# A change to a kernel

A Trainium2 kernel in raw Bass. Each change is traced through the code before it is run; then its result is given, and at the end why.

## The inputs

From the reference program:

~~~python
D_MODEL = 1024
BATCH = 1
SEQ = 512
DEPTH = 1
MEM_LEN = 256
HEAD_DIM = 64
CHUNK = 128
A_GROUPS = 4
A_WIDTH = D_MODEL // 2
A_GROUP_W = A_WIDTH // A_GROUPS
SWA_HEADS = 4
SWA_KV_HEADS = 2
SWA_WIDTH = SWA_HEADS * HEAD_DIM
SWA_KV_WIDTH = SWA_KV_HEADS * HEAD_DIM
WINDOW = 128
MEM_HEADS = 4
MEM_WIDTH = MEM_HEADS * HEAD_DIM
MIX_WIDTH = A_WIDTH + SWA_WIDTH + MEM_WIDTH
IN_WIDTH = 2 * A_WIDTH + SWA_WIDTH + 2 * SWA_KV_WIDTH + MEM_WIDTH + MIX_WIDTH
N_BUCKETS = 32
MAX_DISTANCE = 128
EPS = 1e-6
NEG = -1e30
CHUNK_2 = 64
Q_BLOCK = 128
N_HEADS = 16
N_KV_HEADS = 4
ROPE_DIM = HEAD_DIM // 4
ROPE_THETA = 500000.0
IDX_HEADS = 8
IDX_DIM = 64
TOPK_MAX = 256
SSD_D_INNER = 2 * D_MODEL
SSD_HEAD_DIM = 64
SSD_HEADS = SSD_D_INNER // SSD_HEAD_DIM
SSD_GROUPS = 4
SSD_STATE = 128
SSD_CONV = 4
SSD_XBC = SSD_D_INNER + 2 * SSD_GROUPS * SSD_STATE
N_EXPERT_GROUPS = 4
EXPERTS_PER_GROUP = 8
EXPERT_TOPK = 2
EXPERT_HIDDEN = 256
Q_W = N_HEADS * HEAD_DIM
IN_PROJ_W = sum(SPLITS)
def setup_inputs(seed=0):
    out = dict(first_inputs(seed))
    for name, value in second_inputs(seed + 1).items():
        if name != "x":
            out[name + "_2"] = value
    return out
def setup_inputs(seed=0):
    import zlib
    import numpy as np
    out = dict(_drawn_inputs(seed))
    spreads = {}
    factors = {'mem_norm_g': 4.134,
     'v_norm_b': 4.674,
     'attn_sinks': 4.891,
     'attn_norm_2': 2.69,
     'q_norm_2': 8.0,
     'k_norm_2': 7.108,
     'idx_k_norm_2': 5.445,
     'conv_b_2': 2.752,
     'ssd_norm_2': 3.827,
     'ffn_norm_2': 2.819,
     'b_route_group_2': 4.547,
     'b_route_expert_2': 5.974,
     'd_skip_2': 2.997}
    for name, (base, spread) in spreads.items():
        noise = np.random.default_rng([zlib.crc32(name.encode()), seed]).standard_normal(out[name].shape)
        drawn = base * np.exp(spread * noise) if base else spread * noise
        out[name] = __import__('jax').numpy.asarray(drawn.astype(out[name].dtype))
    for name, factor in factors.items():
        out[name] = (out[name] * factor).astype(out[name].dtype)
    return out
~~~

## The kernel

This version passes the check below. Parts that the changes do not touch are left out, as marked.

~~~python
from contextlib import ExitStack, contextmanager
import numpy as np
import concourse.bass as bass
from concourse import mybir
F32 = mybir.dt.float32
F32R = mybir.dt.float32r
ALU = mybir.AluOpType
ACT = mybir.ActivationFunctionType
AX = mybir.AxisListType
P = 128
S = 512
D = 1024
TT = S // P
KC = D // P
HALF = KC // 2
EPS = 1e-6
NEG = -1e30
MEM = 256
HD = 64
A_U, A_V, SQKV, MQ, Z1 = 0, 512, 1024, 1536, 1792
Q2, KV2, IQ2, IK2, Z2, XBC2, DT2, GA2, GB2 = 0, 1024, 1536, 2048, 2120, 4168, 7240, 7272, 8296
SMALL = 104
# ... lines 23 to 29 left out
class Turns:
    def __init__(self, eng, full, free):
        self.eng, self.full, self.free = eng, full, free
        self.k, self.off, self.half = 0, 0, 0
# ... lines 34 to 42 left out
    def see(self):
        s = self.k % 2
        self.k += 1
        self.eng.wait_ge(self.full, self.off + self.k)
        return s
    def skip(self, n=1):
        self.k += n
# ... lines 50 to 93 left out
def program(nc, d, out):
    w1, w2 = d["w_in"][0], d["w_in_2"][0]
    x1_dram = nc.dram_tensor("x1_scratch", [S, D], F32, kind="Internal").ap()
# ... lines 97 to 102 stand in the diff
            return ctx.enter_context(nc.sbuf_tensor(name, shape, dt))
        def sem(name):
            return ctx.enter_context(nc.semaphore(name))
# ... lines 106 to 108 left out
        unit = sb("unit", [P, 1])
# ... lines 110 to 117 left out
        st = sb("st", [P, 10, 64])
        top = sb("top", [P, 2, 8])
        sm = sb("sm", [P, 6, 4, 4])
        ps = [ctx.enter_context(nc.psum_tensor(f"ps{i}", [P, 4, 512], F32)) for i in range(2)]
# ... lines 122 to 124 left out
        def at(name, kib, shape, dt=F32):
            size = int(np.prod(shape[1:])) * 4
            assert kib * 1024 + size <= ARENA * 1024, name
            return nc.alloc_sbuf_tensor_at(name, shape, dt, offset=base + int(kib * 1024))
        xres = at("xres", 0, [P, TT, D])
        hi = at("hi", 118, [P, KC, S], F32R)
        lo = at("lo", 134, [P, KC, S], F32R)
        stage = at("stage", 150, [P, 2, HALF, 512])
        w_hi, w_lo = at("w_hi", 166, [P, 2, HALF, 512], F32R), at("w_lo", 182, [P, 2, HALF, 512], F32R)
        xn = at("xn", 16, [P, TT, D])
# ... lines 135 to 149 left out
        bias, bias_r = at("bias", 106, [P, 4, 256]), at("bias_r", 110, [P, 4, 256])
        yt1 = at("yt1", 114, [P, 2, 256])
        junk1 = at("junk1", 116, [P, 512])
        sg = at("sg", 0, [P, KC, S])
        qt = at("qt", 16, [P, TT, 1024])
# ... lines 155 to 157 left out
        kvt, kT2 = at("kvt", 48, [P, TT, 512]), at("kT2", 56, [P, 2, S])
# ... lines 159 to 163 left out
        sqr, rel = at("sqr", 92, [P, 2, 1024]), at("rel", 100, [P, 4, 512])
        score, ikT = at("score", 108, [P, 3, 512]), at("ikT", 114, [P, S])
        smt = at("smt", 116, [P, TT, SMALL])
        mT = at("mT", 100, [P, KC, S])
        xd, xe = at("xd", 0, [P, 32, HD]), at("xe", 8, [P, 32, HD])
        yoff = at("yoff", 0, [P, 32, HD])
        xtok = at("xtok", 16, [P, TT, 2048])
        bT, cT, btok = at("bT", 48, [P, 4, S]), at("cT", 56, [P, 4, S]), at("btok", 64, [P, TT, 512])
        cpad, xsT = at("cpad", 72, [P, 4, 3 + S]), at("xsT", 80.125, [P, 4, S])
        decay = at("decay", 72, [P, 32, P])
# ... lines 174 to 181 stand in the diff
        hot = at("hot", 44, [P, 2, TT, N_EXP])
# ... lines 183 to 194 left out
        yg = [at(f"yg{i}", 150 + 4 * i, [P, D]) for i in range(3)]
# ... lines 196 to 200 left out
        w_in_sem = [sem("w_even_in"), sem("w_odd_in")]
        w_split = sem("w_split")
        w_used = sem("w_used")
        turn_full = sem("turn_full")
        turn_free = [sem("turn_free0"), sem("turn_free1")]
        cols_ready, setup_done = sem("cols_ready"), sem("setup_done")
        ss_ready, rms_ready, rows_ready = sem("ss_ready"), sem("rms_ready"), sem("rows_ready")
        hi_ready, lo_ready = sem("hi_ready"), sem("lo_ready")
# ... lines 209 to 212 left out
        s_full, s_free, t_full, v_full, yt_full = (sem(n) for n in ("s_full", "s_free", "t_full", "v_full", "yt_full"))
        pT_ready, yt_ready, yT_ready = sem("pT_ready"), sem("yt_ready"), sem("yT_ready")
        wo_ready, x1_ready, x1_saved, x1_back = sem("wo_ready"), sem("x1_ready"), sem("x1_saved"), sem("x1_back")
        iq_ready, small_ready, kv_ready, q_ready = sem("iq_ready"), sem("small_ready"), sem("kv_ready"), sem("q_ready")
        iq_rows, k_rows, q_rows = sem("iq_rows"), sem("k_rows"), sem("q_rows")
        iqT_ready, kT_ready, qT_ready, rel_ready = sem("iqT_ready"), sem("kT_ready"), sem("qT_ready"), sem("rel_ready")
        sq_ready, rel_used, sel_ready, sga_ready = sem("sq_ready"), sem("rel_used"), sem("sel_ready"), sem("sga_ready")
        conv_in, conv_out, xs_ready, xtok_ready = sem("conv_in"), sem("conv_out"), sem("xs_ready"), sem("xtok_ready")
# ... lines 221 to 227 stand in the diff
        turned, xT_ready, gu_done, sa_ready, act_ready = (sem(n) for n in ("turned", "xT_ready", "gu_done", "sa_ready", "act_ready"))
        act_turned, actT_ready, dn_done, y_ready = (sem(n) for n in ("act_turned", "actT_ready", "dn_done", "y_ready"))
        back_in = [sem(f"back_in{t}") for t in range(TT)]
        out_ready = sem("out_ready")
        x2_ready, out_done = sem("x2_ready"), sem("out_done")
# ... lines 233 to 239 stand in the diff
            (ident[:], d["c_ident"]), (tri[:], d["c_tri"]), (flip[:], d["c_flip"]), (bucket[:], d["c_bucket"]), (outside[:], d["c_outside"]),
# ... lines 241 to 264 left out
        def _(sp):
            tiles = [0]
            def tile(parts):
                n = tiles[0]
                if n >= 2:
                    sp.wait_ge(w_split, n - 1)
                for dst, src in parts(stage[:, n % 2]):
                    sp.dma_start(dst, src).then_inc(w_in_sem[n % 2], 16)
                tiles[0] += 1
            def halves(w, r0, c0, ncols=512):
                for h in range(2):
                    src = w[r0 + 512 * h:r0 + 512 * (h + 1), c0:c0 + ncols].rearrange("(k p) n -> p k n", p=P)
                    tile(lambda t, src=src: [(t[:, a:a + 2, 0:ncols], src[:, a:a + 2, :]) for a in (0, 2)])
# ... lines 278 to 284 stand in the diff
            sp.wait_ge(bias_out, 16)
# ... lines 286 to 291 stand in the diff
            for h in range(2):
# ... lines 293 to 296 left out
            for c0 in (KV2, Q2, Q2 + 512, GA2, GA2 + 512):
                halves(w2, 0, c0)
                if c0 == KV2:
                    sp.wait_ge(x1_ready, 1)
# ... lines 301 to 312 stand in the diff
                    halves(d["w_ssd_branch_2"][0], 1024 * r, 512 * c)
# ... lines 314 to 316 left out
            sp.wait_ge(rows_ready, 4)
            sp.dma_start(rows_dram.rearrange("(t p) n -> p t n", p=P), xn[:]).then_inc(rows_saved, 16)
            def gate_up(e, b):
                for c, w in ((0, e_gate), (1, e_up)):
                    sp.dma_start(w_gu[b][:, c], w[bass.ds(e, 1)].rearrange("e (p k) n -> p (e k) n", p=P)).then_inc(gu_in[b], 16)
            def down(e, b):
                sp.dma_start(w_dn[b][:], e_down[bass.ds(e, 1)].rearrange("e (f p) n -> p (e f) n", p=P)).then_inc(dn_in[b], 16)
            def expert(s):
                return nc.sync.value_load(slot_e[0:1, bass.ds(s, 1)], min_val=0, max_val=N_EXP - 1)
            def store(s, b):
                sp.dma_start(y_dram[bass.ds(s * P, P), :], yg[b][:]).then_inc(y_out[b], 16)
# ... lines 328 to 333 stand in the diff
            with sp.Fori(0, rounds) as i:
                for b in range(3):
                    s = 3 * i + b
                    e = expert(s + 3)
                    sp.wait_ge(gu_done, s + 1)
                    gate_up(e, b)
                    sp.wait_ge(dn_done, s + 1)
                    down(e, b)
                    sp.wait_ge(y_ready, s + 1)
                    store(s, b)
            for s in range(3 * rounds, SLOTS):
                sp.wait_ge(y_ready, s + 1)
                store(s, s % 3)
            for t in range(TT):
                sp.wait_ge(out_ready, t + 1)
                sp.dma_start(out[0, P * t:P * (t + 1), :], xres[:, t, :]).then_inc(out_done, 16)
# ... lines 350 to 369 stand in the diff
                if s >= 3:
                    pool.wait_ge(turned, s - 2)
                nc.gpsimd.indirect_dma_start(xg[s % 3][:], None, rows_dram, bass.IndirectOffsetOnAxis(ap=tab_u[:, s:s + 1], axis=0))\
                    .then_inc(xg_in[s % 3], 16)
# ... lines 374 to 381 left out
        def _(pe):
# ... lines 383 to 386 left out
            x_parts, w_parts, ya_parts = (hi, lo), (w_hi, w_lo), (yah, yal)
            everything = slice(None)
            def weights():
                b = tile[0] % 2
# ... lines 391 to 399 stand in the diff
                            w = parts(w_parts, everything, b, k)
                            w = tuple(a[:, P * m:P * (m + 1)] for a in w)
                            last = matmul3(pe, ps[s][:, m, 0:n], w, parts(x, everything, HALF * half + k, slice(0, n)),
                                           half == 0 and k == 0, half == 1 and k == HALF - 1)
                    if more:
# ... lines 405 to 413 stand in the diff
                            last = matmul3(pe, ps[s][:, t, 0:n],
                                           parts(x, everything, HALF * half + k, slice(P * t, P * (t + 1))),
                                           parts(w_parts, everything, b, k, slice(0, n)),
                                           half == 0 and k == 0, half == 1 and k == HALF - 1)
                    last.then_inc(w_used, 1)
                pe.drain().then_inc(turn_full, 1)
# ... lines 420 to 433 left out
# ... lines 434 to 440 stand in the diff
                        last = matmul3(pe, ps[s][:, 2 + t, 0:MEM],
                                       parts(x_parts, everything, HALF * half + k, slice(P * t, P * (t + 1))),
# ... lines 443 to 452 stand in the diff
                        last = matmul3(pe, ps[s][:, 3, P * t:P * (t + 1)],
                                       parts(x_parts, everything, HALF * half + k, slice(P * t, P * (t + 1))),
# ... lines 455 to 465 stand in the diff
# ... lines 466 to 473 left out
# ... lines 474 to 479 stand in the diff
# ... lines 480 to 483 left out
                    for half in range(2):
                        b = i - 2
                        if 0 <= b < batches:
                            pe.wait_ge(pT_ready, 2 * (base + b) + half + 1)
# ... lines 488 to 527 left out
            def values1(b, h, kb):
                if b < 4:
                    return sv1[:, max(b - 1, 0) + kb, HD * (h // 2):HD * (h // 2 + 1)]
                return mv[:, kb, HD * h:HD * (h + 1)]
            pe.wait_ge(qkv1_ready, 2)
# ... lines 533 to 545 stand in the diff
            turn_rows(lambda t, c: iqt[:, t, P * c:P * (c + 1)], chunks=4)
            pe.wait_ge(iq_rows, 2)
            s = turns.take()
# ... lines 549 to 555 stand in the diff
                    s = turns.take()
                    for h in range(4):
                        i = 4 * h4 + h
                        lanes = slice(HD * (i % 2), HD * (i % 2 + 1))
# ... lines 560 to 576 stand in the diff
# ... lines 577 to 580 left out
            pe.wait_ge(kT_ready, 1)
# ... lines 582 to 596 left out
# ... lines 597 to 602 stand in the diff
            pe.wait_ge(dt_step, 3)
            for c in range(TT):
# ... lines 605 to 611 left out
                for half in range(2):
                    s = turns.take()
                    for h in range(16):
# ... lines 615 to 620 stand in the diff
                for h in range(32):
                    last = pe.matmul(ps[s][:, h // 8, HD * (h % 8):HD * (h % 8 + 1)], decay[:, h, :], xd[:, h, :],
# ... lines 623 to 630 left out
                if c < TT - 1:
                    pe.wait_ge(xe_ready, c + 1)
                    s = turns.take()
                    for g in range(4):
# ... lines 635 to 652 stand in the diff
            pe.wait_ge(hi_ready, 60)
            pe.wait_ge(lo_ready, 15)
# ... lines 655 to 723 left out
        def _(act_eng):
# ... lines 725 to 728 left out
            def norm(rows, n, junk, k):
                for t in range(n):
                    A.activation(junk, rows(t), ACT.Square, accum_out=st[:, 0, k + t:k + t + 1])
                    A.drain()
                A.drain()
                A.activation(st[:, 1, k:k + n], st[:, 0, k:k + n], ACT.Sqrt, scale=1.0 / D, bias=st[:, 9, 0:1]).then_inc(rms_ready, 1)
# ... lines 735 to 773 left out
            A.activation(st[:, 4, 0:16], st[:, 3, 0:16], ACT.Sqrt, scale=1.0 / P, bias=st[:, 9, 0:1]).then_inc(rms_ready, 1)
# ... lines 775 to 778 left out
            A.activation(mqT[:], ps[s][:, 0:2, :], ACT.Copy, scale=HD ** -0.5).then_inc(qkv1_ready, 1)
            A.drain().then_inc(turn_free[s], 1)
            for c in range(2):
# ... lines 782 to 788 stand in the diff
                    A.activation(dst[:, 2 * half:2 * half + 2, 0:width], p_t[:, :, 0:width], ACT.Copy).then_inc(pT_ready, 1)
            for i in range(8 + 3):
# ... lines 791 to 798 left out
                if b >= 0:
                    A.wait_ge(yt_full, b + 1)
                    c0, n = (4, b) if b < 4 else (6, b - 4)
# ... lines 802 to 823 left out
            A.activation(kvt[:], ps[s][:], ACT.Copy).then_inc(kv_ready, 1)
            A.drain().then_inc(turn_free[s], 1)
            s = turns.see()
            A.activation(iqT[:], ps[s][:], ACT.Copy, scale=HD ** -0.5).then_inc(iqT_ready, 1)
            A.drain().then_inc(turn_free[s], 1)
            s = turns.see()
            A.activation(ikT[:], ps[s][:, 0, :], ACT.Copy).then_inc(iqT_ready, 1)
# ... lines 831 to 839 stand in the diff
                if i > 0:
# ... lines 841 to 859 stand in the diff
                    for odd in range(2):
                        last = A.activation(qT2[HD * j:HD * (j + 1), 4 * c + odd:4 * c + odd + 3:2, :],
# ... lines 862 to 867 stand in the diff
# ... lines 868 to 870 left out
                if b >= 0:
                    A.wait_ge(yt_full, 8 + b + 1)
                    n, g = b // 4, b % 4
                    A.activation(yah[:, 2 * g:2 * g + 2, P * n:P * (n + 1)],
                                 p_yt[:, 0:256].rearrange("p (c t) -> p c t", c=2), ACT.Copy).then_inc(yT_ready, 1)
# ... lines 876 to 883 left out
            def into_conv(n):
                s = turns.see()
                if n > 1:
                    A.wait_ge(conv_out, n - 1)
                A.activation(cpad[:, :, 3:3 + S], ps[s][:], ACT.Copy).then_inc(conv_in, 1)
                A.drain().then_inc(turn_free[s], 1)
            def out_of_conv(n, dst):
                A.wait_ge(conv_out, n)
                A.activation(dst[:], dst[:], ACT.Silu).then_inc(xs_ready, 1)
            def rows_back(dst):
                s = turns.see()
                A.activation(dst, ps[s][:], ACT.Copy).then_inc(xtok_ready, 1)
                A.drain().then_inc(turn_free[s], 1)
            A.wait_ge(conv_in, 1)
            into_conv(1)
            out_of_conv(1, bT)
# ... lines 900 to 909 stand in the diff
# ... lines 910 to 912 left out
                for half in range(2):
                    s = turns.see()
                    for h in range(16):
# ... lines 916 to 954 stand in the diff
            A.drain().then_inc(turn_free[s], 1)
            turns.skip(4)
# ... lines 957 to 984 left out
        def _(V):
            turns = Turns(V, turn_full, turn_free)
            his = [0]
            def unit_rows(dst, rows, n, count, k):
                V.wait_ge(rms_ready, count)
                V.reciprocal(st[:, 2, k:k + n], st[:, 1, k:k + n])
                V.drain()
                for t in range(n):
                    last = V.tensor_scalar(dst(t), rows(t), st[:, 2, k + t:k + t + 1], None, ALU.mult)
                return last
# ... lines 995 to 1045 left out
            V.wait_ge(rms_ready, 3)
# ... lines 1047 to 1049 left out
            V.drain()
# ... lines 1051 to 1057 stand in the diff
                last = V.tensor_tensor(yT[:, g, :].rearrange("p (n t) -> p n t", n=TT),
# ... lines 1059 to 1064 left out
            V.tensor_tensor(yT[:, 0:4], yT[:, 0:4], zT[:, 0:4], ALU.mult)
# ... lines 1066 to 1071 stand in the diff
                V.wait_ge(v_full, base + b + 1)
# ... lines 1073 to 1154 left out
            V.wait_ge(rms_ready, 7)
            V.reciprocal(st[:, 5, 20:36], st[:, 4, 20:36])
            V.drain()
# ... lines 1158 to 1186 stand in the diff
                    V.max(top[:, r % 2, :], row)
                    V.drain()
# ... lines 1189 to 1196 stand in the diff
                V.drain()
# ... lines 1198 to 1201 left out
            V.wait_ge(rms_ready, 8)
# ... lines 1203 to 1208 left out
            for i in range(16 + 3):
# ... lines 1210 to 1221 left out
                if b >= 0:
# ... lines 1223 to 1226 left out
                    V.tensor_tensor(yal[o], p_yt[:, 0:256].rearrange("p (c t) -> p c t", c=2), yah[o].bitcast(F32), ALU.subtract)\
                        .then_inc(yal_ready, 1)
# ... lines 1229 to 1235 stand in the diff
            V.tensor_scalar(dtt[:, 3], dtt[:, 2], 1.0, None, ALU.add)
# ... lines 1237 to 1272 left out
            convolve(1, 16, bT)
# ... lines 1274 to 1280 stand in the diff
                V.tensor_copy(st[:, 1, 0:32], ps[s][:, 0, 0:32])
# ... lines 1282 to 1284 left out
                V.tensor_tensor(st[:, 2, 0:32], st[:, 3, 0:32], st[:, 1, 0:32], ALU.subtract).then_inc(acs_ready, 1)
                V.tensor_tensor(xd[:], xtok[:, c, :].rearrange("p (h d) -> p h d", h=32), bc(dts[:, 0, c, :], 2, HD), ALU.mult)\
                    .then_inc(xd_ready, 1)
# ... lines 1288 to 1294 stand in the diff
                    V.tensor_tensor(m, m, bc(cb[:, g, :], 1, 8), ALU.mult).then_inc(m_ready, 1)
# ... lines 1296 to 1306 left out
                if c < TT - 1:
# ... lines 1308 to 1312 left out
                        V.tensor_tensor(state[:], state[:], ps[s][:].rearrange("p g n -> p (g n)"), ALU.add).then_inc(st_ready, 1)
# ... lines 1314 to 1346 stand in the diff
                V.scalar_tensor_tensor(lo[:, c0:c0 + 4], mT[:, c0:c0 + 4], 0.5, hi[:, c0:c0 + 4].bitcast(F32),
                                       ALU.mult, ALU.subtract).then_inc(lo_ready, 1)
            V.wait_ge(x1_back, 16)
            for c in range(2):
                s = turns.see()
# ... lines 1352 to 1358 stand in the diff
                last = V.tensor_scalar(hT[:, 4 + c, :], ps[s][:, c, :], gain("ffn", 4 + c), None, ALU.mult)
            last.then_inc(lo_ready, 1)
# ... lines 1361 to 1499 left out
~~~

## The check

Each version is built for the chip and then run in the instruction-level simulator with its race detector on. The run must end, and the outputs must be finite and agree with the reference within bounds. A version can fail by a data race, a semaphore race, a deadlock, NaN or inf, wrong values, a read of memory that it has not written, or a refusal by the build. The simulator fills memory that was never written with NaN and refuses most reads of bytes that still belong to an earlier tile. The race detector takes semaphore waits and drains, with what follows from them, as order. Queue order serves between TensorE's matmuls and transposes, except in the row-tile case below; on another engine it does not order a compute instruction's write after an earlier compute instruction's read, whatever the distance. It also counts as data races, when nothing orders them, two engines on one PSUM bank and 32-partition quadrant, reads included; two matmuls from different row tiles of one tiling mode into one bank and quadrant; and two Pool instructions in which different Q7 cores both read or both write the same 16 partitions, the cores being counted from each operand's start partition. A wait on an engine's compute instruction covers its earlier compute instructions. Most reads of SBUF or PSUM bytes last written under another tensor's name are refused, padding included.

## Change 1, to the kernel above

~~~diff
--- before.py
+++ after.py
@@ -97,6 +97,8 @@
     bias_dram = nc.dram_tensor("bias_scratch", [4, 384], F32, kind="Internal").ap()
     rows_dram = nc.dram_tensor("rows_scratch", [S, D], F32, kind="Internal").ap()
     y_dram = nc.dram_tensor("y_scratch", [SLOTS * P, D], F32, kind="Internal").ap()
+    mT_dram = nc.dram_tensor("merged_scratch", [P, KC, S], F32, kind="Internal").ap()
+    gates_dram = [nc.dram_tensor(f"gate_scratch{i}", [P, 4, 512], F32, kind="Internal").ap() for i in range(5)]
     e_gate, e_up, e_down = (d[n][0].rearrange("g e k n -> (g e) k n") for n in ("w_gate_2", "w_up_2", "w_down_2"))
     with ExitStack() as ctx:
         def sb(name, shape, dt=F32):
@@ -174,8 +176,11 @@
         state = at("state", 88.25, [P, 2048])
         cb = at("cb", 96.25, [P, 4, P])
         dts = at("dts", 98.25, [P, 3, TT, 32])
-        sgb, sz = at("sgb", 48, [P, KC, S]), at("sz", 64, [P, TT, 512])
-        junk3 = at("junk3", 72, [P, 1024])
+        gate_out = [at(f"gate_out{i}", 100 + 8 * i, [P, 4, 512]) for i in range(2)]
+        sgb = at("sgb", 48, [P, KC, S])
+        sz = [at(f"sz{g}", k, [P, TT, 512]) for g, k in enumerate((64, 72, 80, 88.25))]
+        both = at("both", 64, [P, 4, 512])
+        junk3, junk4 = at("junk3", 96.25, [P, 512]), at("junk4", 48, [P, D])
         ssm = st
         hT = at("hT", 118, [P, KC, S])
         rt = at("rt", 34, [P, 16, TT, 36])
@@ -221,7 +226,10 @@
         dt_step, dt_act = sem("dt_step"), sem("dt_act")
         acs_ready, e_ready, m_ready = sem("acs_ready"), sem("e_ready"), sem("m_ready")
         xd_ready, xe_ready, st_ready = sem("xd_ready"), sem("xe_ready"), sem("st_ready")
-        sgb_ready, sz_ready, gated, y_rows = sem("sgb_ready"), sem("sz_ready"), sem("gated"), sem("y_rows")
+        mT_saved, mT_back, ssd_done, sgb_back = sem("mT_saved"), sem("mT_back"), sem("ssd_done"), sem("sgb_back")
+        sz_back = [sem(f"sz_back{g}") for g in range(3)]
+        gate_saved = [sem("gate_saved0"), sem("gate_saved1")]
+        mT_half, sz_ready, gated, y_rows = sem("mT_half"), sem("sz_ready"), sem("gated"), sem("y_rows")
         rt_step, rt_act = sem("rt_step"), sem("rt_act")
         rows_saved, slots_ready, table_ready = sem("rows_saved"), sem("slots_ready"), sem("table_ready")
         gu_in, dn_in, xg_in, y_out = ([sem(f"{n}{i}") for i in range(3)] for n in ("gu_in", "dn_in", "xg_in", "y_out"))
@@ -233,7 +241,7 @@
         mT_ready = sem("mT_ready")
         yal_ready = sem("yal_ready")
         JOBS = 36
-        TILES = 2 * JOBS
+        JOB_MQ, JOB_SMALL = 4, 10
         PARAMS = 0
         block = ctx.enter_context(nc.Block())
         params = [
@@ -278,7 +286,7 @@
             sp.dma_start(memb[:], d["mem"][0].rearrange("(t p) n -> p t n", p=P)).then_inc(mem_in, 16)
             halves(d["w_mem_kv"][0], 0, 0)
             sp.dma_start(xres[:], d["x"][0].rearrange("(t p) n -> p t n", p=P)).then_inc(x_in, 16)
-            for c0, n in ((SQKV, 512), (A_V, 512), (A_U, 512), (MQ, 256), (Z1, 512), (Z1 + 512, 512)):
+            for c0, n in ((SQKV, 512), (A_V, 512)):
                 halves(w1, 0, c0, n)
             sp.wait_ge(brow_ready, 1)
             sp.dma_start(bias_dram, brow[:]).then_inc(bias_out, 16)
@@ -286,6 +294,8 @@
             for h in range(4):
                 shifted = bass.AP(bias_dram.tensor, h * 384, [[1, P], [1, 256]])
                 sp.dma_start(bias_r[:, h, :], shifted).then_inc(bias_in, 16)
+            for c0, n in ((A_U, 512), (MQ, 256), (Z1, 512), (Z1 + 512, 512)):
+                halves(w1, 0, c0, n)
             for c in range(2):
                 halves(d["w_out"][0], 0, 512 * c)
             halves(w2, 0, IQ2)
@@ -301,12 +311,25 @@
                     sp.dma_start(x1_dram.rearrange("(t p) n -> p t n", p=P), xres[:]).then_inc(x1_saved, 16)
             for c in range(2):
                 halves(d["w_attn_branch_2"][0], 0, 512 * c)
-            for c0 in (XBC2 + 2048, XBC2 + 2560, XBC2, XBC2 + 512, XBC2 + 1024, XBC2 + 1536, GB2, GB2 + 512):
+            for c0 in (XBC2 + 2048, XBC2 + 2560, XBC2):
+                halves(w2, 0, c0)
+            sp.wait_ge(mT_half, 2)
+            sp.dma_start(mT_dram, mT[:]).then_inc(mT_saved, 16)
+            for c0 in (XBC2 + 512, XBC2 + 1024, XBC2 + 1536, GB2, GB2 + 512):
                 halves(w2, 0, c0)
             for g in range(4):
                 halves(w2, 0, Z2 + 512 * g)
+            sp.wait_ge(ssd_done, 1)
+            for i in range(2):
+                sp.wait_ge(gate_saved[i], 16 * (3 - i))
+            for g in range(2):
+                sp.dma_start(sz[g][:], gates_dram[2 + g]).then_inc(sz_back[g], 16)
+            for i in range(2):
+                sp.dma_start(sgb[:, 4 * i:4 * i + 4, :], gates_dram[i]).then_inc(sgb_back, 16)
+            sp.dma_start(sz[2][:], gates_dram[4]).then_inc(sz_back[2], 16)
+            sp.wait_ge(mT_saved, 16)
+            sp.dma_start(mT[:], mT_dram).then_inc(mT_back, 16)
             sp.wait_ge(x1_saved, 16)
-            sp.wait_ge(gated, 1)
             sp.dma_start(xres[:], x1_dram.rearrange("(t p) n -> p t n", p=P)).then_inc(x1_back, 16)
             for r in range(2):
                 for c in range(2):
@@ -328,6 +351,8 @@
             sp.wait_ge(slots_ready, 1)
             for s in range(3):
                 e = expert(s)
+                if s == 1:
+                    sp.wait_ge(xg_in[0], 16)
                 gate_up(e, s)
                 down(e, s)
             rounds = SLOTS // 3 - 1
@@ -350,20 +375,29 @@
             sp.wait_ge(out_done, 16 * TT)
         @block.gpsimd
         def _(pool):
-            def split(b):
-                nc.gpsimd.tensor_tensor(w_hi[:, b], stage[:, b], unit[:].unsqueeze(1).broadcast_to([P, HALF, 512]), ALU.mult)
+            def split(b, n):
+                hi_, lo_, whole = w_hi[:, b, :, 0:n], w_lo[:, b, :, 0:n], stage[:, b, :, 0:n]
+                nc.gpsimd.tensor_tensor(hi_, whole, unit[:].unsqueeze(1).broadcast_to([P, HALF, n]), ALU.mult)
                 pool.drain()
-                nc.gpsimd.tensor_tensor(w_lo[:, b], stage[:, b], w_hi[:, b].bitcast(F32), ALU.subtract).then_inc(w_split, 1)
+                nc.gpsimd.tensor_tensor(lo_, whole, hi_.bitcast(F32), ALU.subtract).then_inc(w_split, 1)
+            def split_job(i, n=512):
+                for b in range(2):
+                    pool.wait_ge(w_in_sem[b], 32 * i + 32)
+                    pool.wait_ge(w_used, 2 * i + (b - 1))
+                    split(b, n)
             nc.gpsimd.memset(unit[:], 1.0)
             pool.drain()
             for b in range(2):
                 pool.wait_ge(w_in_sem[b], 32)
-                split(b)
-            with pool.Fori(1, TILES // 2) as i:
-                for b in range(2):
-                    pool.wait_ge(w_in_sem[b], 32 * i + 32)
-                    pool.wait_ge(w_used, 2 * i + (b - 1))
-                    split(b)
+                split(b, 512)
+            with pool.Fori(1, JOB_MQ) as i:
+                split_job(i)
+            split_job(JOB_MQ, 256)
+            with pool.Fori(JOB_MQ + 1, JOB_SMALL) as i:
+                split_job(i)
+            split_job(JOB_SMALL, SMALL)
+            with pool.Fori(JOB_SMALL + 1, JOBS) as i:
+                split_job(i)
             pool.wait_ge(rows_saved, 16)
             pool.wait_ge(table_ready, 1)
             for s in range(SLOTS):
@@ -391,9 +425,11 @@
                 pe.wait_ge(w_split, tile[1] + tile[0] + 1)
                 tile[0] += 1
                 return b
-            def features(x=x_parts, chunks=4, n=S, more=None):
+            def features(x=x_parts, chunks=4, n=S, more=None, ready=None):
                 s = turns.take()
                 for half in range(2):
+                    if ready:
+                        pe.wait_ge(lo_ready, ready - 1 + half)
                     b = weights()
                     for m in range(chunks):
                         for k in range(HALF):
@@ -405,9 +441,11 @@
                         last = more(s, b, half)
                     last.then_inc(w_used, 1)
                 pe.drain().then_inc(turn_full, 1)
-            def tokens(x=x_parts, n=512, tiles=TT):
+            def tokens(x=x_parts, n=512, tiles=TT, ready=None):
                 s = turns.take()
                 for half in range(2):
+                    if ready:
+                        pe.wait_ge(lo_ready, ready - 1 + half)
                     b = weights()
                     for t in range(tiles):
                         for k in range(HALF):
@@ -434,7 +472,6 @@
             last.then_inc(turn_full, 1)
             pe.wait_ge(rows_ready, 1)
             turn_rows(lambda t, c: xn[:, t, P * c:P * (c + 1)], tiles=2)
-            pe.wait_ge(lo_ready, 2)
             def mem_values(s, b, half):
                 for t in range(2):
                     for k in range(HALF):
@@ -443,10 +480,9 @@
                                        parts(w_parts, everything, b, k, slice(256, 512)),
                                        half == 0 and k == 0, half == 1 and k == HALF - 1)
                 return last
-            features(chunks=2, n=MEM, more=mem_values)
+            features(chunks=2, n=MEM, more=mem_values, ready=2)
             pe.wait_ge(rows_ready, 2)
             turn_rows(lambda t, c: xn[:, t, P * c:P * (c + 1)])
-            pe.wait_ge(lo_ready, 4)
             def swa_values(s, b, half):
                 for t in range(TT):
                     for k in range(HALF):
@@ -455,11 +491,10 @@
                                        parts(w_parts, everything, b, k, slice(384, 512)),
                                        half == 0 and k == 0 and t == 0, half == 1 and k == HALF - 1 and t == TT - 1)
                 return last
-            features(chunks=3, more=swa_values)
+            features(chunks=3, more=swa_values, ready=4)
             tokens()
             features()
             features(chunks=2)
-            features()
             features()
             pe.wait_ge(v_normed, 1)
             pe.wait_ge(wspT_ready, 1)
@@ -474,6 +509,7 @@
             for h in range(4):
                 last = pe.matmul(ps[s][:, h, 0:256], flip[:], bias_r[:, h, :], start=True, stop=True)
             last.then_inc(turn_full, 1)
+            features()
             def attention(batches, scores, values, nkb, pr, pT, yt, base, yt_free):
                 turns.settle()
                 for i in range(batches + 3):
@@ -533,13 +569,11 @@
             pe.wait_ge(mkv_ready, 1)
             attention(8, scores1, values1, lambda b: 1 if b == 0 else 2, lambda b: pr1[:, b % 2], lambda b: pT1, yt1, 0,
                       lambda b: pe.wait_ge(yT_ready, b))
-            pe.wait_ge(lo_ready, 6)
-            tokens()
+            tokens(ready=6)
             tokens()
             pe.wait_ge(rows_ready, 3)
             turn_rows(lambda t, c: qt[:, t, P * c:P * (c + 1)])
-            pe.wait_ge(lo_ready, 8)
-            tokens()
+            tokens(ready=8)
             tokens(n=SMALL)
             tokens()
             pe.wait_ge(iq_rows, 1)
@@ -549,7 +583,6 @@
             for t in range(TT):
                 last = pe.transpose(ps[s][:, 0, P * t:P * (t + 1)], ikt[:, t, :], ident[:])
             last.then_inc(turn_full, 1)
-            tokens()
             pe.wait_ge(iqT_ready, 2)
             for n in range(1, TT):
                 for h4 in range(2):
@@ -560,17 +593,18 @@
                         last = pe.matmul(ps[s][:, h, 0:P * (n + 1)], iqT[lanes, i // 2, P * n:P * (n + 1)],
                                          ikT[lanes, 0:P * (n + 1)], start=True, stop=True)
                     last.then_inc(turn_full, 1)
-            tokens()
-            features()
-            features()
+                if n < TT - 1:
+                    tokens()
             pe.wait_ge(k_rows, 1)
             s = turns.take()
             for c in range(2):
                 for t in range(TT):
                     last = pe.transpose(ps[s][:, c, P * t:P * (t + 1)], kvt[:, t, P * c:P * (c + 1)], ident[:])
             last.then_inc(turn_full, 1)
+            features()
             pe.wait_ge(q_rows, 1)
             turn_rows(lambda t, c: qt[:, t, P * c:P * (c + 1)])
+            features()
             def scores2(b, s):
                 n, g = b // 4, b % 4
                 lanes = slice(HD * (g % 2), HD * (g % 2 + 1))
@@ -597,6 +631,7 @@
             features()
             features()
             turn_back(1)
+            features()
             for j in range(4):
                 features()
                 turn_back(3 + j)
@@ -615,6 +650,10 @@
                         col = dts[:, 1, c, 16 * half + h:16 * half + h + 1].broadcast_to([P, P])
                         last = pe.matmul(ps[s][:, h // 4, P * (h % 4):P * (h % 4 + 1)], col, tri[:], start=True, stop=True)
                     last.then_inc(turn_full, 1)
+                if c == 0:
+                    features()
+                else:
+                    tokens()
                 pe.wait_ge(m_ready, 4 * (c + 1))
                 pe.wait_ge(xd_ready, c + 1)
                 s = turns.take()
@@ -635,18 +674,13 @@
                         last = pe.matmul(ps[s][:, g, :], btok[:, c, P * g:P * (g + 1)], xe[:, 8 * g:8 * (g + 1), :],
                                          start=True, stop=True)
                     last.then_inc(turn_full, 1)
-            features()
-            features()
-            for g in range(4):
-                tokens()
+            tokens()
             for r in range(2):
                 pe.wait_ge(y_rows, r + 1)
                 turn_rows(lambda t, c, r=r: xtok[:, t, 1024 * r + P * c:1024 * r + P * (c + 1)])
-                pe.wait_ge(lo_ready, 10 + 2 * r)
+                features(ready=10 + 2 * r)
                 features()
-                features()
-            pe.wait_ge(lo_ready, 14)
-            tokens()
+            tokens(ready=14)
             tokens()
             pe.wait_ge(rows_ready, 4)
             turn_rows(lambda t, c: xn[:, t, P * c:P * (c + 1)])
@@ -782,7 +816,8 @@
                 s = turns.see()
                 A.activation(zT[:, 4 * c:4 * c + 4, :], ps[s][:], ACT.Silu).then_inc(z1_ready, 1)
                 A.drain().then_inc(turn_free[s], 1)
-            turns.skip(2)
+                if c == 0:
+                    turns.skip(2)
             def turned_probabilities(b, base, width, dst):
                 for half in range(2):
                     A.wait_ge(t_full, 2 * (base + b) + half + 1)
@@ -831,9 +866,6 @@
             A.drain().then_inc(turn_free[s], 1)
             A.wait_ge(sq_ready, 2)
             A.activation(st[:, 4, 20:36], st[:, 3, 20:36], ACT.Sqrt, scale=1.0 / HD, bias=st[:, 9, 0:1]).then_inc(rms_ready, 1)
-            s = turns.see()
-            A.activation(qt[:, :, 0:512], ps[s][:], ACT.Copy).then_inc(q_ready, 1)
-            A.drain().then_inc(turn_free[s], 1)
             for i in range(6):
                 s = turns.see()
                 n = 1 + i // 2
@@ -841,19 +873,21 @@
                     A.wait_ge(rel_used, i)
                 A.activation(rel[:, :, 0:P * (n + 1)], ps[s][:, :, 0:P * (n + 1)], ACT.Relu).then_inc(rel_ready, 1)
                 A.drain().then_inc(turn_free[s], 1)
-            s = turns.see()
-            A.activation(qt[:, :, 512:1024], ps[s][:], ACT.Copy).then_inc(q_ready, 1)
+                if i in (1, 3):
+                    s = turns.see()
+                    A.activation(qt[:, :, 256 * (i - 1):256 * (i - 1) + 512], ps[s][:], ACT.Copy).then_inc(q_ready, 1)
+                    A.drain().then_inc(turn_free[s], 1)
+            s = turns.see()
+            A.activation(kT2[:], ps[s][:, 0:2, :], ACT.Copy).then_inc(kT_ready, 1)
             A.drain().then_inc(turn_free[s], 1)
             A.wait_ge(x1_saved, 16)
-            for c in range(2):
+            def gate_a(c):
                 s = turns.see()
                 A.activation(sg[:, 4 * c:4 * c + 4, :], ps[s][:], ACT.Tanh, scale=0.5).then_inc(sga_ready, 1)
                 A.drain().then_inc(turn_free[s], 1)
+            gate_a(0)
             A.wait_ge(sq_ready, 3)
             A.activation(st[:, 7, 0:64], st[:, 6, 0:64], ACT.Sqrt, scale=1.0 / HD, bias=st[:, 9, 0:1]).then_inc(rms_ready, 1)
-            s = turns.see()
-            A.activation(kT2[:], ps[s][:, 0:2, :], ACT.Copy).then_inc(kT_ready, 1)
-            A.drain().then_inc(turn_free[s], 1)
             for c in range(2):
                 s = turns.see()
                 for j in range(2):
@@ -862,6 +896,7 @@
                                             ps[s][HD * odd:HD * (odd + 1), 2 * j:2 * j + 2, :], ACT.Copy, scale=HD ** -0.5)
                 last.then_inc(qT_ready, 1)
                 A.drain().then_inc(turn_free[s], 1)
+            gate_a(1)
             for i in range(16 + 3):
                 if i < 16:
                     softmax(i, 8, P * (i // 4 + 1), pr2[:, i % 2], pr2[:, i % 2], False)
@@ -900,10 +935,28 @@
             into_conv(2)
             out_of_conv(2, cT)
             rows_back(btok[:])
+            into_conv(3)
+            out_of_conv(3, xsT)
+            saved = [0]
+            def gate(func, scale=1.0):
+                k = saved[0]
+                s = turns.see()
+                if k == 0:
+                    A.wait_ge(mT_saved, 16)
+                if k >= 2:
+                    A.wait_ge(gate_saved[k % 2], 16 * (k // 2))
+                A.activation(gate_out[k % 2][:], ps[s][:], func, scale=scale)
+                A.drain().then_inc(turn_free[s], 1)
+                A.dma_start(gates_dram[k], gate_out[k % 2][:]).then_inc(gate_saved[k % 2], 16)
+                saved[0] += 1
             for j in range(4):
-                into_conv(3 + j)
-                out_of_conv(3 + j, xsT)
+                if j < 3:
+                    into_conv(4 + j)
+                else:
+                    gate(ACT.Tanh, 0.5)
                 rows_back(xtok[:, :, 512 * j:512 * (j + 1)])
+                if j < 3:
+                    out_of_conv(4 + j, xsT)
             for c in range(TT):
                 turns.skip()
                 A.wait_ge(acs_ready, c + 1)
@@ -916,39 +969,42 @@
                         hh = 16 * half + h
                         A.activation(decay[:, hh, :], ps[s][:, h // 4, P * (h % 4):P * (h % 4 + 1)], ACT.Relu,
                                      bias=st[:, 1, hh:hh + 1], scale=-1.0)
-                    A.drain()
+                    A.drain().then_inc(turn_free[s], 1)
                     for g in (2 * half, 2 * half + 1):
                         e = decay[:, 8 * g:8 * g + 8, :]
                         A.activation(e, e, ACT.Exp, scale=-1.0).then_inc(e_ready, 1)
-                    A.drain().then_inc(turn_free[s], 1)
+                if c == 0:
+                    gate(ACT.Tanh, 0.5)
+                else:
+                    gate(ACT.Silu)
                 turns.skip(1 + (c > 0) + (c < TT - 1))
-            for c in range(2):
-                s = turns.see()
-                A.activation(sgb[:, 4 * c:4 * c + 4, :], ps[s][:], ACT.Tanh, scale=0.5).then_inc(sgb_ready, 1)
-                A.drain().then_inc(turn_free[s], 1)
-            for g in range(4):
-                s = turns.see()
-                if g > 0:
-                    A.wait_ge(gated, g)
-                A.activation(sz[:], ps[s][:], ACT.Silu).then_inc(sz_ready, 1)
-                A.drain().then_inc(turn_free[s], 1)
-            A.wait_ge(gated, 4)
-            for g in range(4):
+            def squares(g):
+                A.wait_ge(gated, g + 1)
                 for t in range(TT):
-                    A.activation(junk3[:, 0:512], xtok[:, t, 512 * g:512 * (g + 1)], ACT.Square,
+                    A.activation(junk3[:], xtok[:, t, 512 * g:512 * (g + 1)], ACT.Square,
                                  accum_out=st[:, 0, 32 + 4 * g + t:33 + 4 * g + t])
                     A.drain()
-            A.drain()
-            A.activation(st[:, 1, 32:48], st[:, 0, 32:48], ACT.Sqrt, scale=1.0 / 512, bias=st[:, 9, 0:1]).then_inc(rms_ready, 1)
+            def roots(r):
+                k = 32 + 8 * r
+                A.activation(st[:, 1, k:k + 8], st[:, 0, k:k + 8], ACT.Sqrt, scale=1.0 / 512, bias=st[:, 9, 0:1]).then_inc(rms_ready, 1)
+            squares(0)
+            squares(1)
+            roots(0)
+            squares(2)
+            s = turns.see()
+            A.activation(sz[3][:], ps[s][:], ACT.Silu).then_inc(sz_ready, 1)
+            A.drain().then_inc(turn_free[s], 1)
+            squares(3)
+            roots(1)
             for r in range(2):
                 high_parts("ssd", first=KC * r)
                 turns.skip(2)
             for c0 in (0, 4):
-                A.wait_ge(mT_ready, 1)
+                A.wait_ge(mT_ready, 1 + c0 // 4)
                 A.activation(hi[:, c0:c0 + 4, :], mT[:, c0:c0 + 4, :], ACT.Copy, scale=0.5).then_inc(hi_ready, 4)
             turns.skip(2)
             A.wait_ge(x2_ready, 1)
-            norm(lambda t: xres[:, t, :], TT, junk3[:], 16)
+            norm(lambda t: xres[:, t, :], TT, junk4[:], 16)
             s = turns.see()
             for c in range(4):
                 A.activation(hT[:, c, :], ps[s][:, c, :], ACT.Copy, scale=gain("ffn", c)).then_inc(hi_ready, 1)
@@ -1051,7 +1107,7 @@
             V.tensor_tensor(vt[:], vt[:], bc(v_g[:], 1, TT), ALU.mult)
             V.drain()
             V.tensor_tensor(vt[:], vt[:], bc(v_b[:], 1, TT), ALU.add).then_inc(v_normed, 1)
-            turns.skip(4)
+            turns.skip(3)
             V.wait_ge(bias_in, 64)
             s = turns.see()
             for g in range(4):
@@ -1066,6 +1122,7 @@
             s = turns.see()
             V.tensor_copy(bias[:], ps[s][:, :, 0:256])
             V.drain().then_inc(turn_free[s], 1)
+            turns.skip()
             def probabilities_used(b, base, yt, sinks_too):
                 k = b % 4
                 V.wait_ge(exp_ready, base + b + 1)
@@ -1158,29 +1215,28 @@
             norm_heads(k4, 4, k_g, st[:, 5, 20:36].rearrange("p (t h) -> p t h", t=TT))
             V.drain()
             rope(k4.rearrange("p t (h d) -> p t h d", h=4), 4).then_inc(k_rows, 1)
-            turns.skip(3)
-            for i in range(6):
-                n, h4 = 1 + i // 2, i % 2
-                w = P * (n + 1)
-                turns.skip()
-                V.wait_ge(rel_ready, i + 1)
-                for h in range(4):
-                    k = 4 * h4 + h
-                    iw = smt[:, n, HD + k:HD + k + 1]
-                    if k == 0:
-                        last = V.tensor_scalar(score[:, n - 1, 0:w], rel[:, h, 0:w], iw, None, ALU.mult)
-                    else:
-                        last = V.scalar_tensor_tensor(score[:, n - 1, 0:w], rel[:, h, 0:w], iw, score[:, n - 1, 0:w],
-                                                      ALU.mult, ALU.add)
-                    if h == 3:
-                        last.then_inc(rel_used, 1)
-                    V.drain()
+            turns.skip(2)
             V.memset(sel[:, 0, 0:P], 0.0)
             V.drain()
             V.memset(sel[0:64, 0, 64:P], NEG)
             for n in range(1, TT):
                 w = P * (n + 1)
                 row = score[:, n - 1, 0:w]
+                for h4 in range(2):
+                    turns.skip()
+                    V.wait_ge(rel_ready, 2 * n - 1 + h4)
+                    for h in range(4):
+                        k = 4 * h4 + h
+                        iw = smt[:, n, HD + k:HD + k + 1]
+                        if k == 0:
+                            last = V.tensor_scalar(row, rel[:, h, 0:w], iw, None, ALU.mult)
+                        else:
+                            last = V.scalar_tensor_tensor(row, rel[:, h, 0:w], iw, row, ALU.mult, ALU.add)
+                        if h == 3:
+                            last.then_inc(rel_used, 1)
+                        V.drain()
+                if n < TT - 1:
+                    turns.skip()
                 V.memset(score[0:64, n - 1, P * n + 64:w], -1e38)
                 V.drain()
                 for r in range(TOPK // 8):
@@ -1189,8 +1245,8 @@
                     V.match_replace(row, top[:, r % 2, :], row, -3e38)
                     V.drain()
                 V.tensor_scalar(sel[:, n, 0:w], row, -2e38, NEG, ALU.is_gt, ALU.mult)
-            V.drain()
-            turns.skip(3)
+            turns.skip(2)
+            V.drain()
             V.wait_ge(q_ready, 2)
             for t in (0, 2):
                 V.tensor_tensor(sqr[:], qt[:, t:t + 2, :], qt[:, t:t + 2, :], ALU.mult)
@@ -1229,7 +1285,8 @@
             for c in range(2):
                 s = turns.see()
                 V.wait_ge(sga_ready, c + 1)
-                V.scalar_tensor_tensor(mT[:, 4 * c:4 * c + 4], sg[:, 4 * c:4 * c + 4], 1.0, ps[s][:], ALU.add, ALU.mult)
+                V.scalar_tensor_tensor(mT[:, 4 * c:4 * c + 4], sg[:, 4 * c:4 * c + 4], 1.0, ps[s][:], ALU.add, ALU.mult)\
+                    .then_inc(mT_half, 1)
                 V.drain().then_inc(turn_free[s], 1)
             V.tensor_tensor(dtt[:, 0], smt[:, :, 72:SMALL], bc(dt_b[:], 1, TT), ALU.add).then_inc(dt_step, 1)
             V.wait_ge(dt_act, 1)
@@ -1274,7 +1331,7 @@
             convolve(2, 20, cT)
             for j in range(4):
                 convolve(3 + j, 4 * j, xsT)
-            turns.skip(11)
+            turns.skip(12)
             V.wait_ge(xtok_ready, 5)
             for c in range(TT):
                 s = turns.see()
@@ -1288,7 +1345,7 @@
                 V.drain()
                 V.wait_ge(e_ready, 5 * c + 1)
                 V.tensor_tensor(xe[:], xd[:], bc(st[:, 5, 0:32], 2, HD), ALU.mult).then_inc(xe_ready, 1)
-                turns.skip(2)
+                turns.skip(3)
                 for g in range(4):
                     V.wait_ge(e_ready, 5 * c + 2 + g)
                     m = decay[:, 8 * g:8 * g + 8, :]
@@ -1314,33 +1371,37 @@
                     else:
                         V.tensor_copy(state[:], ps[s][:].rearrange("p g n -> p (g n)")).then_inc(st_ready, 1)
                     V.drain().then_inc(turn_free[s], 1)
-            turns.skip(2)
-            V.drain()
-            for g in range(4):
-                turns.skip()
-                V.wait_ge(sz_ready, g + 1)
-                yg = xtok[:, :, 512 * g:512 * (g + 1)]
-                V.tensor_tensor(yg, yg, sz[:], ALU.mult).then_inc(gated, 1)
-            V.wait_ge(rms_ready, 9)
-            V.reciprocal(st[:, 2, 32:48], st[:, 1, 32:48])
-            V.drain()
-            for g in range(4):
-                for t in range(TT):
-                    yg = xtok[:, t, 512 * g:512 * (g + 1)]
-                    last = V.tensor_scalar(yg, yg, st[:, 2, 32 + 4 * g + t:33 + 4 * g + t], None, ALU.mult)
-                if g % 2:
-                    last.then_inc(y_rows, 1)
+            V.drain().then_inc(ssd_done, 1)
+            turns.skip()
+            for r in range(2):
+                for g in (2 * r, 2 * r + 1):
+                    if g < 3:
+                        V.wait_ge(sz_back[g], 16)
+                    else:
+                        V.wait_ge(sz_ready, 1)
+                    yg = xtok[:, :, 512 * g:512 * (g + 1)]
+                    V.tensor_tensor(yg, yg, sz[g][:], ALU.mult).then_inc(gated, 1)
+                k = 32 + 8 * r
+                V.wait_ge(rms_ready, 9 + r)
+                V.reciprocal(st[:, 2, k:k + 8], st[:, 1, k:k + 8])
+                V.drain()
+                for g in (2 * r, 2 * r + 1):
+                    for t in range(TT):
+                        yg = xtok[:, t, 512 * g:512 * (g + 1)]
+                        last = V.tensor_scalar(yg, yg, st[:, 2, 32 + 4 * g + t:33 + 4 * g + t], None, ALU.mult)
+                last.then_inc(y_rows, 1)
+            V.wait_ge(sgb_back, 32)
+            V.wait_ge(mT_back, 16)
             for r in range(2):
                 low_parts("ssd", first=KC * r)
                 for c in range(2):
                     s = turns.see()
-                    V.wait_ge(sgb_ready, 2)
-                    V.scalar_tensor_tensor(sz[:], sgb[:, 4 * c:4 * c + 4], 1.0, ps[s][:], ALU.add, ALU.mult)
+                    V.scalar_tensor_tensor(both[:], sgb[:, 4 * c:4 * c + 4], 1.0, ps[s][:], ALU.add, ALU.mult)
                     V.drain().then_inc(turn_free[s], 1)
-                    last = V.tensor_tensor(mT[:, 4 * c:4 * c + 4], mT[:, 4 * c:4 * c + 4], sz[:], ALU.add)
-                    if r == 1 and c == 1:
+                    V.tensor_tensor(mT[:, 4 * c:4 * c + 4], mT[:, 4 * c:4 * c + 4], both[:], ALU.add)
+                    last = V.drain()
+                    if r == 1:
                         last.then_inc(mT_ready, 1)
-                    V.drain()
             for c0 in (0, 4):
                 his[0] += 4
                 V.wait_ge(hi_ready, his[0])
@@ -1352,7 +1413,7 @@
                 V.tensor_tensor(xres[:, :, 512 * c:512 * (c + 1)], xres[:, :, 512 * c:512 * (c + 1)], ps[s][:], ALU.add)
                 V.drain().then_inc(turn_free[s], 1)
             V.drain().then_inc(x2_ready, 1)
-            unit_rows(lambda t: xn[:, t, :], lambda t: xres[:, t, :], TT, 10, 16).then_inc(rows_ready, 1)
+            unit_rows(lambda t: xn[:, t, :], lambda t: xres[:, t, :], TT, 11, 16).then_inc(rows_ready, 1)
             turns.skip()
             s = turns.see()
             for c in range(4):
~~~

### Trace

1. Hunks in diff order.
 - Scratch: adds `mT_dram` and five `gates_dram`.
 - Arena: `gate_out0/1` at 100 and 108 KiB, four `sz` at 64, 72, 80, 88.25, `both` at 64, `junk3` at 96.25, `junk4` at 48.
 - Semaphores: adds `mT_saved`, `mT_back`, `ssd_done`, `sgb_back`, `sz_back`, `gate_saved`, `mT_half`; drops `sgb_ready`.
 - SP: delays A_U to Z1 loads behind the bias DMAs; saves and reloads `mT`; reloads gates; waits `xg_in[0]` before expert 1.
 - Pool: splits only 256 columns of job 4 and 104 of job 10.
 - PE: `ready` waits per half; several matmul jobs move between other turns.
 - ACT: gates are computed early and stored; `squares`/`roots` replace one norm; `mT_ready` thresholds become 1 and 2.
 - DVE: skip counts move; indexer merged with top-k; gating split by r; `mT_ready` now increments at c=0 and c=1 of r=1; final count 11.

2. Job numbering. SP order: mem_kv 0, SQKV 1, A_V 2, A_U 3, MQ 4, Z1 5 and 6, w_out 7 and 8, IQ2 9, the small one 10, KV2 11, Q2 12 and 13, GA2 14 and 15, attention branch 16 and 17, XBC 18 to 23, GB2 24 and 25, Z2 26 to 29, SSD branch 30 to 33, two more to reach 36. `JOB_MQ, JOB_SMALL = 4, 10` agree. PE reads columns 0:256 in `features(chunks=2)` and 0:104 in `tokens(n=SMALL)`, so the unsplit columns are not read. For Pool, `2 * i + (b - 1)` at i=4, b=0 gives 7, meaning tiles 0 to 6 are used, as slot 0 needs.

3. Do moved PE jobs meet their consumers? After n=1 and n=2 in the indexer loop PE runs `tokens()` (12, 13); ACT sees them at `i in (1, 3)` and writes columns 0:512 and 512:1024. DVE skips one per n<3, then two (k transposes, gate 14), while ACT takes `kT2`, `gate_a(0)`, two `qT2` turns and `gate_a(1)`. PE order is k, 14, two q turns, 15. These agree; DVE's later skips are partly left out.

4. Convolution turns. PE: 18, 19, `turn_back(1)`, 20, then j: 21+j and `turn_back(3 + j)`. ACT: conv 1, conv 2, `btok`, conv 3, then conv 4+j or, at j=3, `gate(ACT.Tanh, 0.5)` on job 24, then `rows_back`. That is 12 turns, matching `turns.skip(12)`. `turn_back(3)` needs `xs_ready` 3, raised by `out_of_conv(3, xsT)` before the loop; no cycle.

5. The SSD loop. For each c PE issues one DVE turn, two ACT turns, one gate, then the DVE turns. ACT skips 1, sees 2, gates 1, skips 1+(c>0)+(c<3); DVE skips 3. Gates k=0..4 are GB2 twice and Z2 three times; job 29 remains for the trailing `tokens()`. The early `turn_free` follows a drain after the Relu reads, and the Exp works on `decay` in SBUF, so PSUM is safely released.

6. Is `gate_out` (100 to 116) safe over `mT` (100 to 116)? SP saves `mT` after `mT_half` 2; ACT at k=0 waits `mT_saved` 16. k=2, 3, 4 wait `gate_saved` 16, 16, 32 on their slots. Each DMA follows `A.drain()`. SP waits 48 and 32 before reading the gates and reloading `mT`, which fits three stores on slot 0 and two on slot 1. These are the full counts that the Trainium skill's DMA page requires.

7. Reloads over SSD buffers. `ssd_done` follows the drain after DVE has consumed the last turn, so PE reads of `bT`, `cT`, `btok`, `decay`, `xd` precede it. `sz[3]` lies on `state` (88.25 to 96.25); ACT writes it after `squares(2)`, hence after `gated` 3. `junk3` on `cb` follows `gated` 1. `both` over `sz[0]` follows several DVE drains. All ordered.

8. Could gating deadlock? DVE does `gated` 1, 2, waits `rms_ready` 9; ACT does squares 0, 1, `roots(0)`. DVE does `gated` 3, waits `sz_ready` 1; ACT after `squares(2)` takes job 29, which SP loaded before waiting `ssd_done`. Then `gated` 4 and `rms_ready` 10; the last norm gives 11, matching `unit_rows(..., 11, 16)`. It advances.

9. `mT_ready`. Formerly it was incremented only at `r == 1 and c == 1`, so both r=1 matmul jobs had been consumed. Now `if r == 1: last.then_inc(mT_ready, 1)` fires at c=0 as well. ACT runs `A.wait_ge(mT_ready, 1 + c0 // 4)` and then writes `hi[:, c0:c0 + 4, :]`. For c0=0 the threshold is 1. What is PE reading then? At r=1 it issues `features(ready=10 + 2 * r)` (job 32, output c=0) and then `features()` (job 33, output c=1). Both use `x=x_parts`, that is `hi` and `lo`, all eight chunks: `HALF * half + k`. DVE's `mT_ready` 1 follows only the `turn_full` of job 32. Job 33 goes to the other PSUM slot and starts without awaiting DVE's c=0 work.

10. Does another wait on ACT order the write after job 33? Between `high_parts` and the write stands `turns.skip(2)`, which only advances `k`: `def skip(self, n=1): self.k += n`. No `turn_full` wait happens. The `mT_ready` chain on DVE at c=0 has only `turns.see()` for job 32. So ACT's write of `hi[:, 0:4]` and PE's half 0 reads in job 33 are unordered.

11. Does it overlap in time? Half 0 of job 33 is 4 x 4 `matmul3` groups, each apparently several matmuls of 512 columns, at about 216 ns per isolated warm matmul by the Trainium skill's TensorE page; that is near 10 µs for three each. DVE's c=0 work is two fp32 `tensor_tensor`-type passes over 2048 elements, about 2.3 µs each by the VectorE page. ACT can therefore write while half 0 is being read, giving merged values in place of SSD ones too. The detector reports it regardless of timing, since no semaphore orders it.

12. The `lo` side: DVE writes `lo[:, c0:c0+4]` only after its own `see()` for job 33, so that write is ordered. ACT's second write waits `mT_ready` 2, after job 33; only c0=0 is exposed.

13. Remaining: `ready=` waits threshold ready-1 for half 0; where `lo_ready` is raised per half (c0 in 0, 4) this fits, though `low_parts` is left out. `junk4` in `sgb` is written after `x2_ready`, with `sgb` long read.

14. Weighing: the gate spill, reload and turn counts hold on the printed lines. The lowered `mT_ready` threshold leaves ACT's overwrite of `hi[:, 0:4]` unordered with PE's last SSD job, on every schedule. The forecast is a data race on `hi`; wrong values would be its consequence and come second.

Verdict before the run: it fails with a data race (chance of passing: 5 in 100).

### Result

The version failed with a data race.

~~~text
RaceCondition: Single-core race (core 0)
WRITE(hi_50) without proper synchronization with prior op READ(hi_50) which is PE instruction #4453, but this WRITE is only synchronized with PE instructions through #4415.
Prior Instruction I-5775 :  PE Matmult out=[dt.float32@ps0_set+1536:[[2048, 128], [1, 512]]] in=[dt.float32r@hi_50_set:[[4096, 128], [1, 512]], dt.float32r@w_lo_54_set+384:[[4096, 128], [1, 128]]] start_tensor_calc=False stop_tensor_calc=False tile_size=(128, 128) tile_position=(0, 0) 
Current Instruction I-7155 : ACT Activation out=[dt.float32r@hi_50_set:[[4096, 128], [1, 2048]]] in=[dt.float32@mT_107_set:[[4096, 128], [1, 2048]], 0, 0.5, 0] func=ActivationFunctionType.Copy  update:S[hi_ready]+=4
~~~

## Trying a fix

Step 9 found it, and step 10 holds. PE #4453 (I-5775) reads `hi` and `w_lo` in job 33; ACT's write I-7155 is ordered only through PE #4415. A repair must put the reads of `hi[:, 0:4]` in PE's last SSD job before that write. A `turn_full` wait does so and keeps the per-half `mT_ready`.

~~~diff
--- before.py
+++ after.py
@@ -1000,4 +1000,5 @@
                 high_parts("ssd", first=KC * r)
                 turns.skip(2)
+            A.wait_ge(turn_full, turns.off + turns.k)
             for c0 in (0, 4):
                 A.wait_ge(mT_ready, 1 + c0 // 4)
~~~

After the r=1 `turns.skip(2)`, `turns.off + turns.k` is the count that `see` would await for job 33, raised by the drain behind its matmuls. Both writes of `hi` then follow every SSD read. Job 33 needs nothing that ACT does later, so no cycle arises. The count rests on `high_parts`, left out, likely seeing its two transpose turns. A second fault in the many new reloads, hidden by this stop, is the larger risk. Chance of passing: 86 in 100.

The patched version passed the check.

The run confirms that a `turn_full` wait before both writes of `hi` ends the race; the patched version was not run on a chip. It cures the fault with more order than needed: half 0 of job 33 is the last to read `hi[:, 0:4]`, so the overlap of that write with half 1 is given up. By the printed code, holding back the first `mT_ready` increment until DVE's turn for job 33 would also mend it (not run). The count rests on the left-out `high_parts`.

## Why change 1 failed

A TensorE job reads both halves of `hi` whichever half of the output it computes, so a finished output half does not release the same half of the input. Formerly `if r == 1 and c == 1:` protected the write, since the increment then followed DVE's turn for the second job. The values on a chip can be wrong too (not run): the Trainium skill's big-picture page says unsynchronised engines sharing memory are a real hazard.

The trace in hindsight. Steps 9 and 10 decided it, and both hold.

Step 14 is false in "The lowered `mT_ready` threshold": for c0 = 0 the wait was 1 and stays 1, and for c0 = 4 it rises to 2. The increment moved earlier, to c = 0.

Step 11 rests on a guess of three products in the left-out `matmul3`; the 38 instruction gap fits it. Step 3 rests partly on left-out DVE skips, and step 13 on the left-out `low_parts`.

The passing run of the patched version supports the spill, reload and turn counts of steps 4 to 8 in the simulator. It does not test step 12 alone, because the added wait stands before both writes; the printed waits bear that step out.

To carry over. When a semaphore increment is moved to an earlier loop trip, recount which later jobs, on any engine, still read the buffer that the waiter overwrites; `turns.skip` gives no order.
